# A change to a kernel

A Trainium2 kernel in raw Bass. Each change is traced through the code before it is run; then its result is given, and at the end why.

## The inputs

From the reference program:

~~~python
D_MODEL = 1024
BATCH = 1
SEQ = 1024
DEPTH = 1
DEC_BATCH = 8
DEC_SEQ = 4
PAST_LEN = 4096
PAGE_SIZE = 128
MIX_ATTN = D_MODEL // 2
N_HEADS = 8
HEAD_DIM = MIX_ATTN // N_HEADS
N_KV_HEADS = 2
GROUP = N_HEADS // N_KV_HEADS
CONV_CH = D_MODEL - MIX_ATTN
CONV_W = 31
CMP_BLOCK = 32
CMP_STRIDE = 16
CMP_HID = 2 * HEAD_DIM
SLC_BLOCK = 64
TOP_K = 16
WINDOW = 512
Q_BLOCK = 128
D_FF = 4 * D_MODEL
PLE_DIM = 256
Q_COLS = N_HEADS * HEAD_DIM
KV_COLS = 2 * N_KV_HEADS * HEAD_DIM
GATE_COLS = 3 * N_HEADS
CONV_COLS = 2 * CONV_CH
N_IN = Q_COLS + 3 * KV_COLS + GATE_COLS + CONV_COLS
EPS = 1e-6
NEG = -1e30
FORCE_BONUS = 1e4
kernel_name = "nsa_conformer_parallel_heads_step"
F32 = jnp.float32
~~~

The reference program's inputs, by name, type and shape:

~~~text
x_prompt: float32 [1, 1024, 1024]
x_sample: float32 [8, 4, 1024]
p_prompt: float32 [1, 1, 1024, 256]
p_sample: float32 [1, 8, 4, 256]
cache_cmp_kv: float32 [1, 320, 128, 2, 2, 64]
cache_slc_kv: float32 [1, 320, 128, 2, 2, 64]
cache_win_kv: float32 [1, 8, 512, 2, 2, 64]
state_conv: float32 [1, 8, 30, 512]
page_table: int32 [8, 32]
g_attn: float32 [1, 1024]
w_in: float32 [1, 1024, 2328]
w_cmp1: float32 [1, 2, 32, 64, 128]
w_cmp2: float32 [1, 2, 128, 64]
pe_cmp: float32 [1, 2, 32, 64]
conv_w: float32 [1, 31, 512]
conv_b: float32 [1, 512]
ln_conv_g: float32 [1, 512]
ln_conv_b: float32 [1, 512]
w_out: float32 [1, 1024, 1024]
g_mlp: float32 [1, 1024]
w_up: float32 [1, 1024, 4096]
w_down: float32 [1, 4096, 1024]
g_ple: float32 [1, 1024]
w_ple: float32 [1, 256, 1024]
w_ple_gate: float32 [1, 1024, 1024]
g_final: float32 [1024]
~~~

## The kernel

This version passes the check below. Parts that the changes do not touch are left out, as marked.

~~~python
from contextlib import ExitStack
import concourse.bass as bass
from concourse import mybir
ALU = mybir.AluOpType
ACT = mybir.ActivationFunctionType
AX_X = mybir.AxisListType.X
F32 = mybir.dt.float32
F32R = mybir.dt.float32r
I32 = mybir.dt.int32
ds = bass.ds
P = 128
D = 1024
KT = D // P
T = 1024
QB = T // P
B, NEW = 8, 4
SR = B * NEW
R = T + SR
NCH = 3
CH = R // NCH
PAST, PAGE = 4096, 128
NPG = PAST // PAGE
N_POOL = 320
H, KVH, G, DH = 8, 2, 4, 64
# ... lines 25 to 37 left out
EPS = 1e-6
# ... lines 39 to 44 left out
def after(eng, sem, n):
    if n > 0:
        eng.wait_ge(sem, n)
# ... lines 48 to 52 left out
    def at(self, name, shape, dtype, offset):
        return self.nc.alloc_sbuf_tensor_at(name, shape, dtype, offset=self.base + offset)
    def sem(self, name):
        s = self.nc.alloc_semaphore(name=name)
        self.sems.append(s)
        return s
# ... lines 59 to 70 left out
SMALL_OFF = VCS_OFF + 8 * K1
AREA = 58 * K1
def build_program(nc, a):
    with ExitStack() as ctx:
        c = Chip(nc, ctx)
        c.a = a
        small = [SMALL_OFF]
        def keep(name, shape, dtype=F32):
            n = 4
            for s in shape[1:]:
                n *= s
            off = small[0]
            small[0] += -(-n // 32) * 32
            assert small[0] <= AREA
# ... lines 85 to 91 stand in the diff
        c.slope = keep("slope", [P, H])
        c.qscale = keep("qscale", [P, PAIRS])
        c.neg_slope = keep("neg_slope", [P, H])
# ... lines 95 to 104 stand in the diff
        c.VcS = c.at("VcS", [P, 2, B, P], F32, VCS_OFF)
        front(c)
        c.clear_semaphores(c.stored)
        rest(c)
        return c
class Weights:
    def __init__(self, c, name, off, raw_slots=1, nk=KT, split_off=None):
        self.c, self.nk, self.raw_slots = c, nk, raw_slots
        self.raw = [c.at(f"{name}_raw{s}", [P, nk, P], F32, off + 512 * nk * s) for s in range(raw_slots)]
# ... lines 114 to 122 left out
    def load(self, sp, t, s, parts):
        rs = s % self.raw_slots
        after(sp, self.lo_ready, t - self.raw_slots + 1)
        for index, src in parts:
            sp.dma_start(self.raw[rs][index], src).then_inc(self.loaded[rs], 16)
    def split_hi(self, act, t, s, n_parts, nk=None):
# ... lines 129 to 133 left out
        self.c.nc.scalar.activation(self.hi[s][:, 0:nk, :], self.raw[rs][:, 0:nk, :], ACT.Copy).then_inc(self.hi_ready, 1)
# ... lines 135 to 139 left out
    def multiply(self, pe, t, s, ps, xhi, xlo, nk=None, before=None, between=None):
# ... lines 141 to 157 left out
def three(ap):
    return ap.rearrange("p (j n) -> p j n", n=CH)
# ... lines 160 to 173 left out
NR = QB + 1
# ... lines 175 to 202 left out
def front(c):
# ... lines 204 to 245 left out
    raw = [c.at(f"raw{s}", [P, 4, 8 * DH], F32, raw_at[s]) for s in range(4)]
# ... lines 247 to 266 left out
    c.S = [c.at(f"S{i}", [P, KVH, width_of(i)], F32, S_OFF + 2 * S_PLACE[i]) for i in range(2)]
# ... lines 268 to 295 left out
    zeroed, qb_ready, gate_kept, g_moved = c.sem("sampled_zeroed"), c.sem("qb_ready"), c.sem("gate_kept"), c.sem("gates_moved")
    alo_read, q_out, c.q_back = c.sem("a_lo_read"), c.sem("q_spilled"), c.sem("q_back")
    w1_late, w1_loaded, w1_hi, w1_lo, w2_loaded = c.sem("w1_late_loaded"), [c.sem("w1_loaded0"), c.sem("w1_loaded1")], c.sem("w1_hi"), c.sem("w1_lo"), c.sem("w2_loaded")
    raw_loaded = [[c.sem(f"raw_loaded_{queue}{s}") for s in range(4)] for queue in ("sp", "pool")]
# ... lines 300 to 309 left out
    with (nc.psum_tensor("ps_a", [P, 512], F32) as ps_a, nc.psum_tensor("ps_b", [P, 512], F32) as ps_b,
          nc.psum_tensor("ps_p1", [P, NCH, 512], F32) as ps1, nc.psum_tensor("ps_p0", [P, NCH, 512], F32) as ps0, nc.Block() as block):
        ps = (ps0, ps1)
        small = (ps_a, ps_b)
# ... lines 314 to 320 left out
        def load_quad(eng, engine_type, part, g):
# ... lines 322 to 333 left out
            if g == 0:
                pages = [cp_pages[n:n + 1] for n in range(4 * part, 4 * part + 4)]
            else:
# ... lines 337 to 339 left out
                pages = [cs_pages[ds(page, 1)] for page in at]
            for n, page in enumerate(pages):
                half, i = n % 2, 2 * part + n // 2
                eng.dma_start(raw[s][DH * half:DH * half + DH, i, :], page.rearrange("o q f -> (o q) f")).then_inc(raw_loaded[0 if g < 2 else part][s], 16)
        @block.sync
        def _(sp):
# ... lines 346 to 414 left out
            for e in range(3):
                sp.dma_start(c.gate_s[:, :, e], g_dram[e].rearrange("g p -> p g"), allow_slow_non_contiguous=True).then_inc(g_moved, 16)
            for g in range(7, 1 + NQD * B):
                load_quad(sp, mybir.EngineType.SP, 0, g)
            sp.wait_ge(relaid_ready, NQD * B)
# ... lines 420 to 424 left out
        def _(pool):
            nc.gpsimd.memset(c.ident[:], 0.0).then_inc(made, 1)
            nc.gpsimd.memset(c.ones[:], 1.0).then_inc(made, 1)
            nc.gpsimd.memset(c.eps[:], EPS).then_inc(made, 1)
# ... lines 429 to 440 left out
            nc.gpsimd.memset(c.QB[:], 0.0).then_inc(zeroed, 1)
# ... lines 442 to 448 left out
            pool.dma_start(c.pages[0:1, :], a["page_table"].rearrange("(o b) n -> o (b n)", o=1)).then_inc(pages_loaded, 16)
# ... lines 450 to 520 left out
        def _(act):
# ... lines 522 to 532 left out
            def high(r):
                n = n_rows(r)
                for half in range(2):
                    act.wait_ge(turned[half], aux(f"xn{r}") + 1)
                    nc.scalar.activation(Ahi[:, 4 * half:4 * half + 4, P * r:P * r + n], small[half][:, 0:4 * n].rearrange("p (k n) -> p k n", n=n),
                                         ACT.Copy).then_inc(x_hi, 1)
# ... lines 539 to 585 left out
            def silu(n, k):
                if n in SILU_UNITS and k % 2 == 1:
                    act.wait_ge(ln_scaled, NCH)
                    t = 2 * SILU_UNITS.index(n) + k // 2
                    nc.scalar.activation(c.y[:, t, :], c.y[:, t, :], ACT.Silu, bias=c.conv_v[:, 2, t:t + 1],
                                         scale=c.conv_v[:, 1, t:t + 1]).then_inc(ln_done, 1)
# ... lines 592 to 608 left out
            def rooted(r):
# ... lines 610 to 681 left out
            def gelu(n):
# ... lines 683 to 691 left out
                nc.scalar.activation(hid[:, n % 2, 0:w], ps_h[n % 2][:, 0:w], ACT.Gelu_apprx_tanh,
                                     bias=c.pe_bias[:, cc:cc + 1]).then_inc(gelu_done, 1)
# ... lines 694 to 958 left out
        def _(dve):
# ... lines 960 to 981 left out
            def scale(r):
# ... lines 983 to 1100 left out
            def keep(n):
                b, ch = UNITS[n]
                dve.wait_ge(l2_done, n + 1)
                head = slice(DH * (ch % 2), DH * (ch % 2) + DH)
                if b is None:
                    if ch == 0:
                        V_.tensor_copy(c.KcP[:], ps_o[n % 2][:, 0:64]).then_inc(l2_kept, 1)
                    else:
                        V_.tensor_copy(c.VcP[0:64, :], ps_o[n % 2][0:64, 0:P]).then_inc(l2_kept, 1)
                elif ch < 2:
                    V_.tensor_copy(c.KcS[head, b, :], ps_o[n % 2][head, 0:NC]).then_inc(l2_kept, 1)
                else:
                    V_.tensor_copy(c.VcS[:, :, b, head], ps_o[n % 2][:, 0:2 * DH].rearrange("p (f d) -> p f d", d=DH)).then_inc(l2_kept, 1)
            def norm(n):
                j, step = divmod(n - FIRST_NORM, 3)
                if 0 <= j < NCH:
                    part = slice(CH * j, CH * j + CH)
                    def added(x, at):
# ... lines 1119 to 1152 left out
            def value_weights_low(half):
                dve.wait_ge(w1_hi, 2 + half)
                js = slice(8 * half, 8 * half + 8)
                raw = (w1early[:], w1raw[1][:, js, :])[half]
# ... lines 1157 to 1257 left out
class NextNorm:
    def __init__(self, c, name, gain, x_ready, sq, before=0):
        self.c, self.gain, self.sq = c, gain, sq
        self.x_ready, self.before = x_ready, before
# ... lines 1262 to 1264 left out
        self.added = c.sem(f"{name}_sq_added")
    def act(self, act, j, s):
# ... lines 1267 to 1270 left out
        nc.scalar.activation(c.Ahi2[:, ds(j, 1), :].rearrange("p o r -> p (o r)"), x, ACT.Copy,
                             scale=c.gains[:, self.gain, ds(j, 1)]).then_inc(self.hi, 1)
# ... lines 1273 to 1290 left out
        self.summed, self.stat = c.sem(f"{name}_summed"), c.sem(f"{name}_stat")
# ... lines 1292 to 1345 left out
S_OFF = AREA + 76032
PT_OFF = S_OFF + 38400
RAW_OFF = AREA + 143616
# ... lines 1349 to 1355 left out
RAW_PLACE = (AREA + 8192, RAW_OFF, HIY_OFF, HIY_OFF + 8192, AREA)
def attend(c, ps):
    nc, a = c.nc, c.a
    S = c.S + [c.at(f"S{i}", [P, KVH, width_of(i)], F32, S_OFF + 2 * S_PLACE[i]) for i in range(2, QB)]
# ... lines 1360 to 1364 left out
    raw = [c.at(f"s_raw{s}", [P, 8, 256], F32, RAW_PLACE[s]) for s in range(5)]
# ... lines 1366 to 1403 left out
        at = branch_columns(i)
        return [(1, k, at[1][0] + P * k) for k in range(i + 1)] + [(2, k, at[2][0] + P * (k - w0)) for k in range(w0, i + 1)] + [(0, 0, 0)]
    BLOCKS = [blocks_of(i) for g, i in UNITS]
# ... lines 1407 to 1423 left out
        return next((z for z in range(NZ) if START[z] + after_start == st), None)
    def weighed_at(st):
        return next((z for z in range(NZ) if START[z] + (4 if place(z) == 0 else 3) == st), None)
    def chosen_at(st, after_start):
        return next((gr for gr in range(2) if CHOOSE[gr] + after_start == st), None)
    def joined_at(st, after_start):
        return next((gr for gr in range(2) if START[NQ + (NQ + 1) * gr] + after_start == st), None)
# ... lines 1431 to 1490 left out
    def on_sp(sp):
        for h in range(2 * NZ):
# ... lines 1493 to 1495 left out
            for bb in (2 * (h % 2), 2 * (h % 2) + 1):
# ... lines 1497 to 1499 left out
                else:
                    _, pages = nc.values_load_multi_w_load_instructions(
# ... lines 1502 to 1504 left out
    def on_pool(pool):
# ... lines 1506 to 1513 left out
        def bias(z):
# ... lines 1515 to 1539 left out
    def on_pe(pe):
        def bank(t):
# ... lines 1542 to 1565 left out
        def turn(k):
            n, b0 = groups[k]
            blocks = BLOCKS[n][b0:b0 + 2]
# ... lines 1569 to 1686 left out
    def on_act(act):
# ... lines 1688 to 1699 left out
        def bank(t):
            act.wait_ge(t_done, turn_no[t] + 1)
            return ps_T[:, turn_no[t] % 3, :]
        def keep(k):
            w = 2 * P * len(BLOCKS[groups[k][0]][groups[k][1]:groups[k][1] + 2])
            nc.scalar.activation(PTs[k % 4][:, 0:w], bank(("p", k))[:, 0:w], ACT.Copy).then_inc(kept[0], 1)
        def keep_keys(z, bb):
            nc.scalar.activation(KT_[bb][:], bank(("k", z, bb)), ACT.Copy).then_inc(kept[0], 1)
        def keep_weights(z):
            nc.scalar.activation(PTq[:].rearrange("p j r -> p (j r)"), bank(("q", z)), ACT.Copy).then_inc(kept[0], 1)
            if place(z) < 2:
                w = P * (3 if place(z) == 0 else 1)
                nc.scalar.activation(PTn[:].rearrange("p j r -> p (j r)")[:, 0:w], bank(("n", z))[:, 0:w], ACT.Copy).then_inc(kept[0], 1)
        def keep_o(n):
            g, i = UNITS[n]
            act.wait_ge(pv_done, n + 1)
            nc.scalar.activation(c.mixA[:, g, P * i:P * i + P], ps_O[:, 0:P], ACT.Copy).then_inc(o_kept, 1)
        def quad_exps(z):
# ... lines 1718 to 1720 left out
            if place(z) < 2:
                e = 1 - place(z)
                x = Snew[:, e, 0:SR]
                nc.scalar.activation(x, x, ACT.Exp, bias=shift, scale=slope, accum_out=part_sum[:, z % 2, 1:2]).then_inc(sx_done, 1)
            else:
                nc.scalar.activation(alpha[:, z % 2:z % 2 + 1], mx[:, place(z) - 1:place(z)], ACT.Exp, bias=shift, scale=slope).then_inc(sx_done, 1)
            nc.scalar.activation(Ss[z % 2][:], Ss[z % 2][:], ACT.Exp, bias=shift, scale=slope, accum_out=part_sum[:, z % 2, 0:1]).then_inc(sx_done, 1)
        late = []
        for n in range(NU):
            for j, share in enumerate(with_step(n)):
# ... lines 1731 to 1749 left out
                if gr is not None:
                    act.wait_ge(cmp_ready, gr + 1)
                    nc.scalar.activation(Pc[:], Pc[:], ACT.Exp, bias=nm[:, 2:3], scale=c.row_slope[:, 0:1], accum_out=csum[:, 0:1]).then_inc(cmp_exp, 1)
# ... lines 1753 to 1756 left out
                if k is not None:
                    if k == 0:
                        act.wait_ge(t_done, turn_no["o", NZ - 2] + 1)
                    nc.scalar.activation(c.y_hi[:, k, :], c.y[:, k, :], ACT.Copy).then_inc(c.mix_hi, 1)
# ... lines 1761 to 1764 left out
        for g in range(PAIRS):
# ... lines 1766 to 1768 left out
            nc.scalar.activation(c.mix_hi_part[:, g, :], c.mixA[:, g, :], ACT.Copy).then_inc(c.mix_hi, 1)
    def on_dve(dve):
        V_ = nc.vector
# ... lines 1772 to 1776 left out
        def bank(t):
# ... lines 1778 to 1808 left out
        def keep(k):
            w = 2 * P * len(BLOCKS[groups[k][0]][groups[k][1]:groups[k][1] + 2])
            V_.tensor_copy(PTs[k % 4][:, 0:w], bank(("p", k))[:, 0:w]).then_inc(kept[1], 1)
        def keep_keys(z, bb):
            V_.tensor_copy(KT_[bb][:], bank(("k", z, bb))).then_inc(kept[1], 1)
# ... lines 1814 to 1828 left out
        def choose(gr):
            V_.tensor_tensor(score[:, 0:64], bank(("i", gr))[:, 0:64], bonus[:, 0:64], ALU.add).then_inc(kept[1], 1)
# ... lines 1831 to 1936 left out
HID_OFF = AREA
# ... lines 1938 to 1951 left out
    with nc.psum_tensor("ps", [P, 8, 512], F32) as ps, nc.Block() as block:
# ... lines 1953 to 1972 left out
                on_dve(dve)
HALF = R // 2
HC = HALF // 2
# ... lines 1976 to 1982 stand in the diff
        def blocks(name, off, width):
            n = 4 * KH * width
            return (c.at(f"{name}_hi", [P, KH, width], F32R, off), c.at(f"{name}_lo", [P, KH, width], F32R, off + n),
                    c.at(f"{name}_sum", [P, KH, width], F32, off + n))
        self.a11 = blocks("a11", S_OFF, HALF)
# ... lines 1988 to 1994 stand in the diff
        self.s3_sum, self.s3_hi, self.s3_lo = c.sem("s3_sum"), c.sem("s3_hi"), c.sem("s3_lo")
        self.s1_part, self.s1_sum, self.s1_hi, self.s1_lo = c.sem("s1_part"), c.sem("s1_sum"), c.sem("s1_hi"), c.sem("s1_lo")
        self.s2_sum, self.s2_hi, self.s2_lo = c.sem("s2_sum"), c.sem("s2_hi"), c.sem("s2_lo")
        self.s4_sum, self.s4_hi, self.s4_lo = c.sem("s4_sum"), c.sem("s4_hi"), c.sem("s4_lo")
    def g(self, j):
        return self.c.gains[:, self.gain, j:j + 1]
    def x(self, j, half):
        return self.c.xT[:, j, HALF * half:HALF * half + HALF]
    def act(self, act, j):
        nc, m = self.c.nc, j // 2
        act.wait_ge(self.x_ready, j + 1)
        if j % 2:
            nc.scalar.activation(self.a2[0][:, m, :], self.c.xT[:, j, :], ACT.Copy, scale=self.g(j)).then_inc(self.hi, 1)
        else:
            nc.scalar.activation(self.a11[0][:, m, :], self.x(j, 0), ACT.Copy, scale=self.g(j)).then_inc(self.hi, 1)
        after(act, self.added, j - 1)
        nc.scalar.activation(self.sq[j % 2][:], self.c.xT[:, j, :], ACT.Square).then_inc(self.sq_ready, 1)
        if j % 2 == 0:
            act.wait_ge(self.s3_sum, m + 1)
            nc.scalar.activation(self.s3[0][:, m, :], self.s3[2][:, m, :], ACT.Copy, scale=self.g(j)).then_inc(self.s3_hi, 1)
    def dve(self, dve, j):
        V_, m = self.c.nc.vector, j // 2
# ... lines 2017 to 2024 left out
        V_.scalar_tensor_tensor(out=self.a11[1][:, m, :], in0=self.x(j, 0), scalar=self.g(j), in1=self.a11[0][:, m, :].bitcast(F32),
                                op0=ALU.mult, op1=ALU.subtract).then_inc(self.lo, 1)
        dve.wait_ge(self.s3_hi, m + 1)
        V_.scalar_tensor_tensor(out=self.s3[1][:, m, :], in0=self.s3[2][:, m, :], scalar=self.g(j), in1=self.s3[0][:, m, :].bitcast(F32),
                                op0=ALU.mult, op1=ALU.subtract).then_inc(self.s3_lo, 1)
    def pool(self, pool, j):
        c, nc = self.c, self.c.nc
        pool.wait_ge(self.sq_ready, j + 1)
        if j == 0:
            nc.gpsimd.tensor_tensor(c.rstd[:], self.sq[0][:], c.eps[:].to_broadcast([P, R]), ALU.add).then_inc(self.added, 1)
        else:
            pool.wait_ge(self.added, j)
            nc.gpsimd.tensor_tensor(c.rstd[:], c.rstd[:], self.sq[j % 2][:], ALU.add).then_inc(self.added, 1)
def out_projection(c, ps):
# ... lines 2039 to 2042 left out
    sq = [c.at(f"sq_o{s}", [P, R], F32, AREA + 33792 + 4224 * s) for s in range(2)]
    W = c.W_out
    N = HalfOperands(c, 1, W.free, sq)
    c.N_out = N
# ... lines 2047 to 2053 stand in the diff
        for t in range(KT):
            n = slice(t * P, t * P + P)
            W.load(sp, t, t % 2, [((slice(0, DH), slice(0, PAIRS)), heads[0, :, :, n]), ((slice(DH, P), slice(0, PAIRS)), heads[1, :, :, n]),
                                  ((slice(0, P), slice(PAIRS, KT)), conv[:, :, n])])
            if t == 1:
                sp.wait_ge(c.mix_lo, CT)
                sp.dma_start(c.xT[:, 0:CT, :].rearrange("p k r -> p (k r)"), c.x_spill[:, 0:CT * R]).then_inc(x_back, 16)
                sp.wait_ge(c.pv_done, c.n_units)
                sp.wait_ge(c.bank_kept[1], c.sampled_kept)
# ... lines 2063 to 2069 stand in the diff
            W.split_lo(pool, t, t % 2)
            N.pool(pool, t - 2)
        N.pool(pool, KT - 2)
# ... lines 2073 to 2077 left out
    def on_pe(pe):
        for t in range(KT):
# ... lines 2080 to 2087 left out
            for n, k in enumerate(K_ORDER):
                if t == 0:
                    pe.wait_ge(c.mix_lo, n + 1)
                for m, (w, x) in enumerate(((W.hi, hi), (W.hi, lo), (W.lo, hi))):
                    for j in range(NCH):
                        mm = nc.tensor.matmul(banks[t % 2][:, j, 0:CH], w[t % 2][:, k, :], x(k)[:, CH * j:CH * j + CH],
                                              start=(n == 0 and m == 0), stop=(n == KT - 1 and m == 2))
                if t == KT - 1 and n == CT - 1:
                    mm.then_inc(c.y_used, 1)
            mm.then_inc(W.done, 1)
    def add_rows(dve, t):
        dve.wait_ge(W.done, t + 1)
        nc.vector.tensor_tensor(three(c.xT[:, t, :]), banks[t % 2][:, :, 0:CH], three(c.xT[:, t, :]), ALU.add).then_inc(W.free, 1)
    def on_dve(dve):
        dve.wait_ge(x_back, 32)
        for t in range(KT - 1):
            add_rows(dve, t)
# ... lines 2105 to 2111 stand in the diff
NS_UP = len(PRODUCTS)
def hidden_up(c, ps):
# ... lines 2114 to 2126 stand in the diff
    t3, t2_part, t2, t4, t1 = c.sem("t3_made"), c.sem("t2_part"), c.sem("t2_made"), c.sem("t4_made"), c.sem("t1_made")
    p1_kept, p7_kept = c.sem("p1_kept"), c.sem("p7_kept")
    u2, u3, u4 = c.sem("u2_made"), c.sem("u3_made"), c.sem("u4_made")
# ... lines 2130 to 2141 stand in the diff
    def raw_there(eng, n):
        eng.wait_ge(raw_loaded[n % 2], 16 * (n // 2 + 1))
    def on_sp(sp):
        def pair(n):
# ... lines 2146 to 2149 left out
            else:
                sp.wait_ge(lo_ready, AT[n - 2, "p3"] + 1)
            sp.dma_start(raw[n % 2][:], up[:, :, 2 * P * n:2 * P * n + 2 * P]).then_inc(raw_loaded[n % 2], 16)
        def store(n, half):
# ... lines 2154 to 2157 left out
            sp.dma_start(c.h_dram[2 * n + half], (cs1, cs2)[half][:]).then_inc(h_stored[half], 16)
# ... lines 2159 to 2167 left out
        c.store_hidden = store
    def on_pool(pool):
# ... lines 2170 to 2175 left out
        def third(n):
            pool.wait_ge(p7_kept, n + 1)
            pool.wait_ge(u2, n + 1)
            after(pool, h_stored[0], 16 * n)
            nc.gpsimd.tensor_tensor(cs1[:, HALF:R], tmp2[:], tmp7[:], ALU.add).then_inc(u3, 1)
        def lower_right(n):
            pool.wait_ge(c12, n + 1)
            nc.gpsimd.tensor_tensor(cs2[:, HALF:R], cs2[:, HALF:R], tmp7[:], ALU.add).then_inc(c22, 1)
        for s in range(3):
            low(s)
        N.pool(pool, KT - 1)
# ... lines 2187 to 2193 stand in the diff
                lower_right(n)
        third(NP - 1)
        c.lower_right = lower_right
    def on_act(act):
        def high(s):
            n, kind = PRODUCTS[s]
            if s >= 4:
                act.wait_ge(done, s - 3)
            elif s < 2:
                act.wait_ge(before.done, KT - 1)
            else:
                act.wait_ge(before.done, KT)
            if kind in ("p1", "p2", "p3"):
                raw_there(act, n)
                src = block(n, int(kind != "p1"), int(kind == "p3"))
            elif kind == "p6":
                act.wait_ge(t2, n + 1)
                src = t2_neg[:]
            else:
                act.wait_ge({"p7": t3, "p4": t4, "p5": t1}[kind], n + 1)
                src = w_sum[s % 4][:]
# ... lines 2215 to 2222 stand in the diff
            nc.scalar.activation(two(tmp7[:]), region(n, "p7"), ACT.Copy).then_inc(p7_kept, 1)
        def square(n, half):
            act.wait_ge((r1, r2)[half], n + 1)
            x = (cs1, cs2)[half]
            nc.scalar.activation(x[:], x[:], ACT.Square).then_inc((h1, h2)[half], 1)
        def s1_part(m):
            nc.scalar.activation(N.s1[2][:, m, :], N.x(2 * m, 1), ACT.Copy, scale=N.g(2 * m)).then_inc(N.s1_part, 1)
        def operand_high(ops, made, ready, m):
            act.wait_ge(made, m + 1)
            nc.scalar.activation(ops[0][:, m, :], ops[2][:, m, :], ACT.Copy).then_inc(ready, 1)
# ... lines 2233 to 2267 stand in the diff
            n, kind = PRODUCTS[s - 4]
            if kind == "p1":
                keep_p1(n)
            elif kind == "p7":
                keep_p7(n)
            high(s)
            if kind == "p5" and n:
                square(n, 0)
            elif kind == "p2" and n >= 2:
                square(n - 1, 1)
        c.keep_p7, c.square_hidden = keep_p7, square
# ... lines 2279 to 2285 stand in the diff
                if first is not None:
                    first(k)
                for m in range(2):
                    for j in range(2):
                        nc.tensor.matmul(ps[:, bank + j, 0:HC], w_hi[s % 4][:, k, :], ops[m][:, k, c0 + HC * j:c0 + HC * j + HC],
                                         start=(k == 0 and m == 0), stop=False)
            pe.wait_ge(lo_ready, s + 1)
            for k in range(KH):
                for j in range(2):
                    mm = nc.tensor.matmul(ps[:, bank + j, 0:HC], w_lo[s % 4][:, k, :], ops[0][:, k, c0 + HC * j:c0 + HC * j + HC],
                                          start=False, stop=(k == KH - 1))
            mm.then_inc(done, 1)
        def mean_squares():
            pe.wait_ge(N.added, KT)
            pe.wait_ge(p7_kept, 1)
            pe.wait_ge(c11, 1)
            for j in range(NCH):
                mm = nc.tensor.matmul(ps[:, 2 + j, 0:CH], c.ones[:], c.rstd[:, CH * j:CH * j + CH], start=True, stop=True)
            mm.then_inc(summed, 1)
# ... lines 2305 to 2307 left out
        pe.wait_ge(N.s3_lo, KH)
        product(1)
        pe.wait_ge(before.free, KT)
        product(2, lambda k: pe.wait_ge(N.lo, 2 * k + 2))
        pe.wait_ge(c.o_kept, c.n_units)
# ... lines 2313 to 2321 stand in the diff
    def on_dve(dve):
        V_ = nc.vector
        def slot(n, kind):
            s = AT[n, kind]
# ... lines 2326 to 2332 left out
        def make_t3(n):
            raw_there(dve, n)
            V_.tensor_tensor(slot(n, "p7"), block(n, 1, 1), block(n, 0, 1), ALU.subtract).then_inc(t3, 1)
        def make_t2(n):
            raw_there(dve, n)
            if n:
                dve.wait_ge(lo_ready, AT[n - 1, "p6"] + 1)
# ... lines 2340 to 2342 left out
        def make_t4(n):
            dve.wait_ge(t2, n + 1)
            V_.tensor_tensor(slot(n, "p4"), block(n, 1, 0), t2_neg[:], ALU.add).then_inc(t4, 1)
        def make_t1(n):
            V_.tensor_tensor(slot(n, "p5"), block(n, 0, 1), block(n, 0, 0), ALU.subtract).then_inc(t1, 1)
        def upper_left(n):
# ... lines 2349 to 2360 stand in the diff
            after(dve, h_stored[1], 16 * n)
            V_.tensor_tensor(two(cs2[:, HALF:R]), region(n, "p5"), two(tmp2[:]), ALU.add).then_inc(u4, 1)
        def lower_left(n):
            dve.wait_ge(done, AT[n, "p4"] + 1)
            dve.wait_ge(u3, n + 1)
            V_.tensor_tensor(two(cs1[:, HALF:R]), region(n, "p4"), two(cs1[:, HALF:R]), ALU.add).then_inc(c21, 1)
        def upper_right(n):
            dve.wait_ge(done, AT[n, "p3"] + 1)
            dve.wait_ge(u4, n + 1)
            V_.tensor_tensor(two(cs2[:, 0:HALF]), region(n, "p3"), two(cs2[:, HALF:R]), ALU.add).then_inc(c12, 1)
        def rectify(n, half):
            if half == 0:
                dve.wait_ge(c11, n + 1)
# ... lines 2374 to 2378 left out
            V_.scalar_tensor_tensor(out=x, in0=x, scalar=0.0, in1=c.rstd[:] if n else x, op0=ALU.max, op1=ALU.mult).then_inc((r1, r2)[half], 1)
        def s1_sum(m):
            dve.wait_ge(N.s1_part, m + 1)
            x = N.s1[2][:, m, :]
            V_.scalar_tensor_tensor(out=x, in0=N.x(2 * m + 1, 1), scalar=N.g(2 * m + 1), in1=x, op0=ALU.mult, op1=ALU.add).then_inc(N.s1_sum, 1)
        def s2_sum(m):
            dve.wait_ge(N.s1_sum, m + 1)
            V_.scalar_tensor_tensor(out=N.s2[2][:, m, :], in0=N.x(2 * m, 0), scalar=N.g(2 * m), in1=N.s1[2][:, m, :],
                                    op0=ALU.mult, op1=ALU.subtract).then_inc(N.s2_sum, 1)
        def s4_sum(m):
            dve.wait_ge(N.s2_sum, m + 1)
            V_.scalar_tensor_tensor(out=N.s4[2][:, m, :], in0=N.x(2 * m + 1, 0), scalar=N.g(2 * m + 1), in1=N.s2[2][:, m, :],
                                    op0=ALU.mult, op1=ALU.add).then_inc(N.s4_sum, 1)
# ... lines 2392 to 2432 stand in the diff
        upper_right(0)
        make_t4(1)
        make_t1(1)
# ... lines 2436 to 2441 left out
        dve.wait_ge(inverse, NCH)
# ... lines 2443 to 2446 left out
        for n in range(2, NP):
# ... lines 2448 to 2451 left out
            make_t1(n)
            rectify(n - 1, 1)
            second(n)
            if n + 1 < NP:
# ... lines 2456 to 2459 left out
        c.last_pair = lower_left, rectify, fourth, upper_right
    c.up_done, c.up_lo, c.h_stored, c.consumed = done, lo_ready, h_stored, consumed
    return on_sp, on_pool, on_act, on_pe, on_dve
# ... lines 2463 to 2469 stand in the diff
def hidden_down(c, ps):
    nc, a = c.nc, c.a
    NF = FF // P
    Hhi = [c.at(f"Hhi{i}", [P, R], F32R, F_PLACE[i]) for i in range(NF)]
    Hlo = [c.at(f"Hlo{i}", [P, R], F32R, F_PLACE[i] + 4224) for i in range(NF)]
    Hraw = [c.at(f"Hraw{i}", [P, R], F32, F_PLACE[i] + 4224) for i in range(NF)]
    sq = [c.at(f"sq{s}", [P, R], F32, HID_OFF + 67584 + 4224 * s) for s in range(2)]
    down = a["w_down"].rearrange("o (k p) n -> p (o k) n", p=P)
    W = Weights(c, "wd", RAW_OFF, 2, KT, KCS_OFF)
    N = NextNorm(c, "m", 2, W.free, sq, N_DOWN - KT)
# ... lines 2480 to 2490 left out
    h_part, h_scaled, h_hi, h_lo = c.sem("h_part"), c.sem("h_scaled"), c.sem("h_hi"), c.sem("h_lo")
# ... lines 2492 to 2495 left out
    def on_sp(sp):
        def weights(t):
# ... lines 2498 to 2500 left out
            for i, f in enumerate(F_ORDER[F_FIRST[g]:F_FIRST[g] + GROUPS[g]]):
# ... lines 2502 to 2505 left out
            for i, f, n in runs:
                sp.dma_start(W.raw[t % 2][:, i:i + n, :], down[:, f:f + n, P * j:P * j + P]).then_inc(W.loaded[t % 2], 16)
        def hidden(i):
            f = F_ORDER[i]
            sp.wait_ge(c.h_stored[f % 2], 16 * (f // 2 + 1))
# ... lines 2511 to 2517 stand in the diff
            elif i < 24:
                sp.wait_ge(W.done, KT)
# ... lines 2520 to 2522 left out
        sp.wait_ge(c.up_lo, AT[NP - 2, "p3"] + 1)
        weights(0)
        weights(1)
        c.store_hidden(NP - 2, 0)
        hidden(0)
        hidden(1)
        c.store_hidden(NP - 2, 1)
        for i in range(2, 8):
            hidden(i)
# ... lines 2532 to 2541 stand in the diff
                sp.wait_ge(W.done, N_DOWN - KT)
                sp.dma_start(p_rows[:], a["p_prompt"].rearrange("o b (r p) f -> p (o b r) f", p=P)).then_inc(p_loaded, 16)
# ... lines 2544 to 2562 left out
    def on_act(act):
        def weights_high(t):
            nk = GROUPS[tiles[t][0]]
            act.wait_ge(W.loaded[t % 2], loaded_by(t))
            if t < 2:
                act.wait_ge(c.up_done, AT[NP - 1, ("p4", "p3")[t]] + 1)
            after(act, W.done, t - 1)
            nc.scalar.activation(W.hi[t % 2][:, 0:nk, :], W.raw[t % 2][:, 0:nk, :], ACT.Copy).then_inc(W.hi_ready, 1)
        def hidden_high(i):
# ... lines 2572 to 2574 left out
            nc.scalar.activation(Hhi[i][:], Hraw[i][:], ACT.Copy).then_inc(h_hi, 1)
        hidden_high(0)
        hidden_high(1)
        c.keep_p7(NP - 1)
        hidden_high(2)
        weights_high(0)
        hidden_high(3)
        c.square_hidden(NP - 1, 0)
# ... lines 2583 to 2592 stand in the diff
                N.act(act, t - 2 - (N_DOWN - KT), t % 2)
        for s in range(2):
            N.act(act, KT - 2 + s, s)
            lead.act(act, s)
    def on_pe(pe):
        def turn_p(q):
            if q == 0:
                pe.wait_ge(p_loaded, 32)
            after(pe, c.p_kept, q - 1)
# ... lines 2602 to 2607 left out
        for t, (g, j) in enumerate(tiles):
            if t == 0:
                pe.wait_ge(c.consumed["p7"], NP)
                pe.wait_ge(c.consumed["p4"], NP)
            elif t == 1:
                pe.wait_ge(c.consumed["p5"], NP)
                pe.wait_ge(c.consumed["p3"], NP)
# ... lines 2615 to 2623 left out
    def on_dve(dve):
        V_ = nc.vector
# ... lines 2626 to 2629 left out
        def scale_hidden(i):
            n = UNSCALED.index(i)
            dve.wait_ge(h_loaded[i % 8], 16 * (i // 8 + 1))
            V_.tensor_tensor(Hraw[i][:], Hraw[i][:], c.rstd[:], ALU.mult).then_inc(h_part, 1)
            dve.wait_ge(h_part, n + 1)
            V_.tensor_tensor(Hraw[i][:], Hraw[i][:], c.rstd[:], ALU.mult).then_inc(h_scaled, 1)
# ... lines 2636 to 2653 left out
        for t, (g, j) in enumerate(tiles):
# ... lines 2655 to 2663 left out
            V_.tensor_tensor(x, banks[t % 2][:, :, 0:CH], x, ALU.add).then_inc(W.free, 1)
# ... lines 2665 to 2674 left out
def embedding(c, ps):
# ... lines 2676 to 2681 left out
    rstd = c.at("rstd_ple", [P, R], F32, HID_OFF + 58880)
# ... lines 2683 to 2685 left out
    W, before, ssq, sq = c.W_ple, c.W_mlp, c.rstd, c.sq
# ... lines 2687 to 2698 left out
    TURN_BANKS, SUM_BANK = (1, 5, 3), 2
    LATE_BANKS = {6: 0, 7: 4, 8: 6}
# ... lines 2701 to 2734 left out
    def on_pool(pool):
        def add(n):
# ... lines 2737 to 2740 left out
            if n in (0, KT):
                if n == 0:
                    pool.wait_ge(rms.stat, NCH)
                nc.gpsimd.tensor_tensor(x, s, c.eps[:].to_broadcast([P, width(n)]), ALU.add).then_inc(ssq_added, 1)
# ... lines 2745 to 2755 left out
    def on_act(act):
        def high(t):
            last = max(n for n in range(NUSE) if USES[n][2] == t - 2)
            act.wait_ge(W.loaded[t % 2], 16 * (t // 2 + 1))
            act.wait_ge(g_done, last + 1)
            nc.scalar.activation(W.hi[t % 2][:], W.raw[t % 2][:], ACT.Copy).then_inc(W.hi_ready, 1)
# ... lines 2762 to 2765 left out
        def next_norm(n):
# ... lines 2767 to 2774 left out
            nc.scalar.activation(x, x, ACT.Copy, scale=c.gains[:, 3, r:r + 1]).then_inc(x_scaled, 1)
        def roots(part):
            for r0, r1, n in ((0, 6, P),) if part == 0 else ((6, QB, P), (QB, NR, SR)):
                act.wait_ge(stat, 1 if part == 0 else 5)
                nc.scalar.activation(rs[0:n, r0:r1], rs[0:n, r0:r1], ACT.Sqrt).then_inc(stat, 1)
        def row(r):
# ... lines 2781 to 2785 left out
            nc.scalar.activation(rows[r % 4][0:n, 0:512], ps[0:n, TURN_BANKS[2 * r % 3] if r < 6 else LATE_BANKS[r], :], ACT.Copy, scale=rs[0:n, r:r + 1]).then_inc(kept_a, 1)
        act.wait_ge(c.p_kept, 5)
        nc.scalar.activation(Phi[:], c.pT[:], ACT.Copy).then_inc(p_hi, 1)
        act.wait_ge(c.ple_loaded, 16)
        act.wait_ge(before.done, c.n_down)
        nc.scalar.activation(plw_hi[:], c.ple_raw[:], ACT.Copy).then_inc(plw_split, 1)
# ... lines 2792 to 2809 left out
    def on_pe(pe):
# ... lines 2811 to 2882 left out
        def turn_late(r, k):
            bank = LATE_BANKS[r] if k < 4 else TURN_BANKS[r - 6]
# ... lines 2885 to 2902 left out
    def on_dve(dve):
        V_ = nc.vector
        def gated(n):
            dve.wait_ge(g_done, n + 1)
            after(dve, x_added, n - 1)
            V_.tensor_tensor(cut(n, sg[n % 2][:, 0:width(n)]), pieces(n, gate_banks(n)), cut(n, rstd[:, columns(n)]), ALU.mult).then_inc(g_read, 1)
# ... lines 2909 to 2916 left out
        def stats(part):
            dve.wait_ge(stat_done, part + 1)
            blocks = ((0, 6, P),) if part == 0 else ((6, QB, P), (QB, NR, SR))
            for r0, r1, n in blocks:
                V_.tensor_scalar(rs[0:n, r0:r1], ps[0:n, SUM_BANK, r0:r1], 1.0 / D, EPS, ALU.mult, ALU.add).then_inc(stat, 1)
# ... lines 2922 to 2934 left out
        for n in range(NUSE):
            if n >= KT + 1 and n - 1 < KT + 6:
                t = n - 1
                dve.wait_ge(W.hi_ready, t + 1)
                V_.tensor_tensor(W.lo[t % 2][:], W.raw[t % 2][:], W.hi[t % 2][:].bitcast(F32), ALU.subtract).then_inc(W.lo_ready, 1)
# ... lines 2940 to 2976 left out
~~~

## The check

Each version is built for the chip and then run in the instruction-level simulator with its race detector on. The run must end, and the outputs must be finite and agree with the reference within bounds. A version can fail by a data race, a semaphore race, a deadlock, NaN or inf, wrong values, a read of memory that it has not written, or a refusal by the build. The simulator fills memory that was never written with NaN and refuses most reads of bytes that still belong to an earlier tile.

## Change 1, to the kernel above

~~~diff
--- before.py
+++ after.py
@@ -85,7 +85,6 @@
             return c.at(name, shape, dtype, off)
         c.ident = keep("ident", [P, P])
         c.ones = keep("ones", [P, P])
-        c.pages = keep("pages", [1, B * NPG], I32)
         c.gains = keep("gains", [P, 4, KT])
         c.conv_w = keep("conv_w", [P, CT, CW])
         c.conv_v = keep("conv_v", [P, 3, CT])
@@ -95,10 +94,13 @@
         c.neg_row_slope = keep("neg_row_slope", [P, 1])
         c.row_slope = keep("row_slope", [P, 1])
         c.pe_bias = keep("pe_bias", [P, 2])
+        c.gate_s = keep("gate_s", [P, 2, 3])
+        c.eps = keep("eps", [P, 1])
+        c.eps_col = keep("eps_col", [P, 1])
+        c.dead_off = small[0]
+        c.pages = keep("pages", [1, B * NPG], I32)
         c.gate_p = keep("gate_p", [P, QB, 3 * H])
-        c.gate_s = keep("gate_s", [P, 2, 3])
         c.QB = keep("QB", [P, B, 32])
-        c.eps = keep("eps", [P, 1])
         c.xT = c.at("xT", [P, KT, R], F32, XT_OFF)
         c.rstd = c.at("rstd", [P, R], F32, RSTD_OFF)
         c.KcS = c.at("KcS", [P, B, 256], F32, KCS_OFF)
@@ -1976,7 +1978,8 @@
 KH = KT // 2
 NP = FF // P // 2
 A2_OFF = S_OFF + 33792
-Z_OFF = AREA + 50688
+Z_OFF = AREA + 16896
+S2_OFF = AREA + 59136
 class HalfOperands:
     def __init__(self, c, gain, x_ready, sq):
         self.c, self.gain, self.sq, self.x_ready = c, gain, sq, x_ready
@@ -1988,7 +1991,7 @@
         self.s3 = blocks("s3", S_OFF + 16896, HALF)
         self.a2 = blocks("a2", A2_OFF, R)
         self.s1 = blocks("s1", AREA, HALF)
-        self.s2 = blocks("s2", AREA + 16896, HALF)
+        self.s2 = blocks("s2", S2_OFF, HALF)
         self.s4 = blocks("s4", AREA + 33792, HALF)
         self.hi, self.lo = c.sem("op_hi_ready"), c.sem("op_lo_ready")
         self.sq_ready, self.added = c.sem("op_sq_ready"), c.sem("op_sq_added")
@@ -2047,7 +2050,7 @@
     c.y_used = c.sem("y_used")
     heads = a["w_out"][0, 0:H * DH, :].rearrange("(e i d) n -> e d i n", e=KVH, d=DH)
     conv = a["w_out"][0, H * DH:, :].rearrange("(k p) n -> p k n", p=P)
-    zeroed = c.sem("zeroed")
+    zeroed = c.zeroed = c.sem("zeroed")
     banks = (ps[:, 0:3, :], ps[:, 4:7, :])
     def on_sp(sp):
         sp.wait_ge(c.t_done, c.slot_free)
@@ -2063,7 +2066,8 @@
                 sp.dma_start(c.xT[:, CT:KT, :].rearrange("p k r -> p (k r)"), c.x_spill[:, CT * R:KT * R]).then_inc(x_back, 16)
     def on_pool(pool):
         nc.gpsimd.memset(c.eps[:], 0.0).then_inc(zeroed, 1)
-        pool.wait_ge(zeroed, 1)
+        nc.gpsimd.memset(c.eps_col[:], EPS).then_inc(zeroed, 1)
+        pool.wait_ge(zeroed, 2)
         W.split_lo(pool, 0, 0)
         W.split_lo(pool, 1, 1)
         for t in range(2, KT):
@@ -2105,7 +2109,8 @@
             N.dve(dve, t)
     c.add_out_rows = add_rows
     return on_sp, on_pool, on_act, on_pe, on_dve
-FIRST_PRODUCTS = [(0, "p1"), (0, "p7"), (0, "p2"), (0, "p4"), (0, "p5"), (0, "p6"), (1, "p1"), (0, "p3")]
+FIRST_PRODUCTS = [(0, "p1"), (0, "p7"), (0, "p2"), (0, "p4"), (1, "p1"), (0, "p5"), (0, "p6"), (0, "p3")]
+FIRST_BANKS = (0, 1, 2, 3, 0, 1, 2)
 KINDS = ("p1", "p2", "p6", "p7", "p4", "p5", "p3")
 PRODUCTS = FIRST_PRODUCTS + [(n, kind) for n in range(1, NP) for kind in KINDS if (n, kind) != (1, "p1")]
 AT = {p: s for s, p in enumerate(PRODUCTS)}
@@ -2114,13 +2119,14 @@
     nc, a = c.nc, c.a
     N, before = c.N_out, c.W_out
     up = a["w_up"].rearrange("o (k p) n -> p (o k) n", p=P)
-    raw = [c.at(f"up_raw{s}", [P, KT, 2 * P], F32, (RAW_OFF, Z_OFF + 16832)[s]) for s in range(2)]
+    raw = [c.at(f"up_raw{s}", [P, KT, 2 * P], F32, (RAW_OFF, AREA + 50688)[s]) for s in range(2)]
     w_hi = [c.at(f"up_hi{s}", [P, KH, P], F32R, KCS_OFF + 2048 * s) for s in range(4)]
     w_lo = [c.at(f"up_lo{s}", [P, KH, P], F32R, KCS_OFF + 8192 + 2048 * s) for s in range(4)]
     w_sum = [c.at(f"up_sum{s}", [P, KH, P], F32, KCS_OFF + 8192 + 2048 * s) for s in range(4)]
     cs1, cs2 = c.at("cs1", [P, R], F32, Z_OFF), c.at("cs2", [P, R], F32, Z_OFF + 4224)
     t2_neg = c.at("t2_neg", [P, KH, P], F32, Z_OFF + 8448)
-    tmp1, tmp2, tmp7 = [c.at(f"tmp{n}", [P, HALF], F32, Z_OFF + 10496 + 2112 * i) for i, n in enumerate((1, 2, 7))]
+    tmp1 = [c.at(f"tmp1_{s}", [P, HALF], F32, (Z_OFF + 10496, c.dead_off)[s]) for s in range(2)]
+    tmp2, tmp7 = [c.at(f"tmp{n}", [P, HALF], F32, Z_OFF + 12608 + 2112 * i) for i, n in enumerate((2, 7))]
     c.h_dram = nc.dram_tensor("hidden", [FF // P, P, R], F32, kind="Internal").ap()
     raw_loaded = [c.sem(f"up_raw_loaded{s}") for s in range(2)]
     hi_ready, lo_ready, done = c.sem("up_hi_ready"), c.sem("up_lo_ready"), c.sem("up_done")
@@ -2130,12 +2136,16 @@
     c11, c21, c12, c22 = c.sem("c11_made"), c.sem("c21_made"), c.sem("c12_made"), c.sem("c22_made")
     r1, r2, h1, h2 = c.sem("r1_made"), c.sem("r2_made"), c.sem("h1_made"), c.sem("h2_made")
     h_stored = [c.sem("h1_stored"), c.sem("h2_stored")]
-    summed, mean_ready, rooted, inverse = c.sem("n1_summed"), c.sem("n1_mean"), c.sem("n1_root"), c.sem("n1_inverse")
+    summed, rooted, inverse = c.sem("n1_summed"), c.sem("n1_root"), c.sem("n1_inverse")
     consumed = {"p1": p1_kept, "p2": c11, "p6": u2, "p7": p7_kept, "p4": c21, "p5": u4, "p3": c12}
     def block(n, row, col):
         return raw[n % 2][:].rearrange("p (k e) f -> p k e f", e=2)[:, :, row, P * col:P * col + P]
+    def bank_of(s):
+        return 2 * (FIRST_BANKS[s] if s < 7 else (s - 7) % 4)
+    def product_before(s):
+        return next(x for x in range(s - 1, -1, -1) if bank_of(x) == bank_of(s))
     def region(n, kind):
-        bank = 2 * (AT[n, kind] % 4)
+        bank = bank_of(AT[n, kind])
         return ps[:, bank:bank + 2, 0:HC]
     def two(ap):
         return ap.rearrange("p (j n) -> p j n", n=HC)
@@ -2187,7 +2197,9 @@
         low(3)
         for s in range(4, NS_UP):
             n, kind = PRODUCTS[s - 4]
-            if kind == ("p7" if n else "p6"):
+            if s == AT[0, "p6"] + 3:
+                third(0)
+            elif kind == "p7" and n:
                 third(n)
             low(s)
             if kind == "p3":
@@ -2215,8 +2227,9 @@
             nc.scalar.activation(w_hi[s % 4][:], src, ACT.Copy).then_inc(hi_ready, 1)
         def keep_p1(n):
             act.wait_ge(done, AT[n, "p1"] + 1)
-            after(act, u2, n)
-            nc.scalar.activation(two(tmp1[:]), region(n, "p1"), ACT.Copy).then_inc(p1_kept, 1)
+            after(act, u2, n - 1)
+            after(act, c11, n - 1)
+            nc.scalar.activation(two(tmp1[n % 2][:]), region(n, "p1"), ACT.Copy).then_inc(p1_kept, 1)
         def keep_p7(n):
             act.wait_ge(done, AT[n, "p7"] + 1)
             after(act, c22, n)
@@ -2233,35 +2246,35 @@
         s1_high = lambda m: operand_high(N.s1, N.s1_sum, N.s1_hi, m)
         s2_high = lambda m: operand_high(N.s2, N.s2_sum, N.s2_hi, m)
         s4_high = lambda m: operand_high(N.s4, N.s4_sum, N.s4_hi, m)
+        high(0)
+        high(1)
         act.wait_ge(c.y_used, 1)
         for m in range(3):
             s1_part(m)
-        high(0)
         for m in range(3):
             s1_high(m)
-        high(1)
+        for m in range(3):
+            s2_high(m)
         high(2)
         N.act(act, KT - 1)
         s1_part(3)
         high(3)
         keep_p1(0)
+        s1_high(3)
+        s2_high(3)
+        keep_p7(0)
         high(4)
-        s2_high(0)
-        keep_p7(0)
-        s2_high(1)
-        s2_high(2)
-        s1_high(3)
+        act.wait_ge(N.added, KT)
+        for m in range(KH):
+            s4_high(m)
         high(5)
-        s2_high(3)
         high(6)
-        s4_high(0)
+        act.wait_ge(summed, 1)
+        act.wait_ge(c.zeroed, 2)
+        nc.scalar.activation(three(c.rstd[:]), ps[:, 2:2 + NCH, 0:CH], ACT.Sqrt, bias=c.eps_col[:, 0:1], scale=1.0 / D).then_inc(rooted, 1)
         high(7)
-        for m in range(1, KH):
-            s4_high(m)
+        keep_p1(1)
         high(8)
-        act.wait_ge(mean_ready, 1)
-        nc.scalar.activation(c.rstd[:], c.rstd[:], ACT.Sqrt).then_inc(rooted, 1)
-        keep_p1(1)
         high(9)
         high(10)
         for s in range(11, NS_UP):
@@ -2279,7 +2292,7 @@
     def on_pe(pe):
         def product(s, first=None):
             n, kind = PRODUCTS[s]
-            bank = 2 * (s % 4)
+            bank = bank_of(s)
             ops, c0 = {"p1": (N.a11, 0), "p2": (N.a2, 0), "p4": (N.a2, HALF), "p7": (N.s3, 0), "p5": (N.s1, 0), "p6": (N.s2, 0), "p3": (N.s4, 0)}[kind]
             pe.wait_ge(hi_ready, s + 1)
             for k in range(KH):
@@ -2313,9 +2326,9 @@
         product(3)
         mean_squares()
         for s in range(4, NS_UP):
-            n, kind = PRODUCTS[s - 4]
+            n, kind = PRODUCTS[product_before(s)]
             if s == 5:
-                pe.wait_ge(mean_ready, 1)
+                pe.wait_ge(rooted, 1)
             pe.wait_ge(consumed[kind], n + 1)
             made = {(0, "p5"): N.s1_lo, (0, "p6"): N.s2_lo, (0, "p3"): N.s4_lo}.get(PRODUCTS[s])
             product(s, made and (lambda k: pe.wait_ge(made, k + 1)))
@@ -2349,12 +2362,12 @@
             dve.wait_ge(done, AT[n, "p2"] + 1)
             dve.wait_ge(p1_kept, n + 1)
             after(dve, h_stored[0], 16 * n)
-            V_.tensor_tensor(two(cs1[:, 0:HALF]), region(n, "p2"), two(tmp1[:]), ALU.add).then_inc(c11, 1)
+            V_.tensor_tensor(two(cs1[:, 0:HALF]), region(n, "p2"), two(tmp1[n % 2][:]), ALU.add).then_inc(c11, 1)
         def second(n):
             dve.wait_ge(done, AT[n, "p6"] + 1)
             dve.wait_ge(p1_kept, n + 1)
             after(dve, u3, n)
-            V_.tensor_tensor(two(tmp2[:]), region(n, "p6"), two(tmp1[:]), ALU.add).then_inc(u2, 1)
+            V_.tensor_tensor(two(tmp2[:]), region(n, "p6"), two(tmp1[n % 2][:]), ALU.add).then_inc(u2, 1)
         def fourth(n):
             dve.wait_ge(done, AT[n, "p5"] + 1)
             dve.wait_ge(u2, n + 1)
@@ -2392,41 +2405,35 @@
         def operand_low(ops, high, ready, m):
             dve.wait_ge(high, m + 1)
             V_.tensor_tensor(ops[1][:, m, :], ops[2][:, m, :], ops[0][:, m, :].bitcast(F32), ALU.subtract).then_inc(ready, 1)
-        def mean_square():
-            dve.wait_ge(summed, 1)
-            V_.tensor_scalar(three(c.rstd[:]), ps[:, 2:2 + NCH, 0:CH], 1.0 / D, EPS, ALU.mult, ALU.add).then_inc(mean_ready, 1)
         def invert(j):
             dve.wait_ge(rooted, 1)
             x = c.rstd[:, CH * j:CH * j + CH]
             V_.reciprocal(x, x).then_inc(inverse, 1)
-        dve.wait_ge(c.y_used, 1)
+        make_t3(0)
         for m in range(3):
             s1_sum(m)
-        make_t3(0)
+        for m in range(3):
+            s2_sum(m)
+        for m in range(3):
+            operand_low(N.s1, N.s1_hi, N.s1_lo, m)
+        c.add_out_rows(dve, KT - 1)
         make_t2(0)
-        c.add_out_rows(dve, KT - 1)
         make_t4(0)
-        s2_sum(0)
-        s2_sum(1)
         N.dve(dve, KT - 1)
-        make_t1(0)
-        s2_sum(2)
         s1_sum(3)
         s2_sum(3)
-        for m in range(KH):
-            operand_low(N.s1, N.s1_hi, N.s1_lo, m)
+        operand_low(N.s1, N.s1_hi, N.s1_lo, 3)
         upper_left(0)
-        mean_square()
         for m in range(KH):
             s4_sum(m)
+        make_t1(0)
+        for m in range(KH):
             operand_low(N.s2, N.s2_hi, N.s2_lo, m)
+        for m in range(KH):
+            operand_low(N.s4, N.s4_hi, N.s4_lo, m)
         second(0)
-        operand_low(N.s4, N.s4_hi, N.s4_lo, 0)
-        operand_low(N.s4, N.s4_hi, N.s4_lo, 1)
         lower_left(0)
         fourth(0)
-        operand_low(N.s4, N.s4_hi, N.s4_lo, 2)
-        operand_low(N.s4, N.s4_hi, N.s4_lo, 3)
         make_t2(1)
         make_t3(1)
         rectify(0, 0)
@@ -2463,7 +2470,7 @@
 GROUPS = (8, 8, 8, 4, 4)
 F_FIRST = (0, 8, 16, 24, 28)
 F_ORDER = tuple(range(2, 10)) + (0, 1) + tuple(range(10, FF // P))
-F_PLACE = ([S_OFF + 8448 * i for i in range(8)] + [AREA + 8448 * i for i in range(8)] + [S_OFF + 8448 * i for i in range(8)]
+F_PLACE = ([S_OFF + 8448 * i for i in range(8)] + [AREA + 8448 * i for i in (0, 1, 4, 5, 6, 7, 2, 3)] + [S_OFF + 8448 * i for i in range(8)]
            + [AREA + 8448 * i for i in (0, 1, 5, 6, 2, 3, 4, 7)])
 UNSCALED = (F_ORDER.index(0), F_ORDER.index(1))
 N_DOWN = len(GROUPS) * KT
@@ -2511,7 +2518,7 @@
             if i < 8:
                 sp.wait_ge(c.up_done, AT[NP - 1, "p1" if i < 2 else "p7" if i < 4 else "p4"] + 1)
             elif i < 16:
-                sp.wait_ge(c.up_done, AT[NP - 1, "p5" if i < 10 else "p6" if i < 12 else "p3"] + 1)
+                sp.wait_ge(c.up_done, AT[NP - 1, "p5" if i < 10 else "p3"] + 1)
                 if i >= 14:
                     for half in range(2):
                         sp.wait_ge(c.h_stored[half], 16 * NP)
@@ -2532,10 +2539,11 @@
         weights(2)
         c.store_hidden(NP - 1, 0)
         weights(3)
-        c.store_hidden(NP - 1, 1)
         for t, (g, j) in enumerate(tiles):
             if t >= 4:
                 weights(t)
+            if t == 4:
+                c.store_hidden(NP - 1, 1)
             if ahead(g, j) is not None:
                 hidden(ahead(g, j))
             if t == N_DOWN - KT + 2:
@@ -2583,10 +2591,11 @@
         for i in range(4, 8):
             hidden_high(i)
         weights_high(1)
-        c.square_hidden(NP - 1, 1)
         for t, (g, j) in enumerate(tiles):
             if t >= 2:
                 weights_high(t)
+            if t == 3:
+                c.square_hidden(NP - 1, 1)
             if ahead(g, j) is not None:
                 hidden_high(ahead(g, j))
             if t - 2 >= N_DOWN - KT:
~~~

### Trace

1. Hunks in order.
- Small area: `gate_s`, `eps` move ahead of `dead_off`; `eps_col` is new; `pages`, `gate_p`, `QB` come last.
- `Z_OFF` becomes AREA+16896; `S2_OFF` = AREA+59136 holds `s2`.
- Pool: memset of `eps_col`, `zeroed` counts to 2.
- `FIRST_PRODUCTS` reordered, with `FIRST_BANKS`, `bank_of`, `product_before`.
- up_raw1 moves to AREA+50688; `tmp1` gets two slots, the second at `dead_off`.
- `mean_ready` goes; ACT takes the root straight from PSUM.
- Pool's condition for `third(0)` is rewritten; ACT and DVE openings are reordered; the DVE wait on `y_used` goes.
- `F_PLACE`, the waits in `hidden`, and the last store and square move.

2. Small-area bytes, padded to 32. Before: 512+512+1024+128+512+64, six of 32, 768+32+1024+32 = 4800. After: 4832. The named tensors xT 33792, rstd 4224, KcS and VcS 8192 each sum to 54400, and AREA is 59392 if K1 is 1024. Packed tightly that leaves 4992, so 160 bytes remain. The offset lines are left out, but growth is one 32-byte entry.

3. Does `tmp1_1` fit over dead bytes? It needs 2112; `pages`, `gate_p` and `QB` give 1024+768+1024 = 2816. First write is `keep_p1(1)`, behind `done` ≥ 5. The PE reaches that product after every output-projection matmul, and those consume attention's results, to which pages, gates and QB lead. The exact last reads are left out; the dependence runs through `c.o_kept` and `mix_lo`.

4. Is `eps_col` written before read? Pool does `memset(c.eps_col[:], EPS).then_inc(zeroed, 1)`; ACT does `act.wait_ge(c.zeroed, 2)`, which needs both increments. A [P,1] bias is a legal ACTIVATE operand, and ACT may read PSUM. The formula is sqrt(sum/D + EPS), as before.

5. New AREA map: s1 0..16896; Z 16896..33728 (cs1, cs2 4224 each, t2_neg 2048, tmp1_0, tmp2, tmp7 2112 each: 16832); s4 33792..50688; raw1 50688..58880; s2 59136..76032 = `S_OFF`. Nothing overlaps.

6. `sq` sits at 33792..42240, the same bytes as s4's high half. `s4_high` is now preceded by `act.wait_ge(N.added, KT)`, so Pool has read every square. `s4_sum` writes 42240 upward, clear of `sq`.

7. Banks. s=0..6 use pairs 0,1,2,3,0,1,2; s=7 onward (s-7)%4. Mean squares write banks 2,3,4: p7's pair (waits `p7_kept` 1) and p2's bank 4 (waits `c11` 1). Predecessors:
- s=4 (1,p1) after s=0: `p1_kept` 1.
- s=5 (0,p5) after p7, plus `rooted` 1, which frees banks 2..4 for s=6 too.
- s=7 after s=4: `p1_kept` 2.
- s=8 after p5: u4. s=9 after p6: u2. s=10 after s=3 p4: c21. s=11 after s=7: c12.
- From then on the distance is 4. `region` uses the same function, so readers match.
While ACT reads 2..4, PE can only be in product 4, banks 0,1. No conflict.

8. `tmp1` rotation: `keep_p1(n)` waits u2 ≥ n-1 and c11 ≥ n-1, which says both readers of n-2 finished. For n=2, both ≥ 1. Last, n=15: both ≥ 14. Holds.

9. Deadlock, opening. DVE `make_t3(0)` needs raw 0 (and the left-out slot wait). ACT: high(0), high(1) need `before.done` 7 and t3. Then `y_used`, `s1_part`; DVE `s1_sum`, `s2_sum`; ACT `s1_high`, `s2_high`; DVE lows for m<3, then row 7. ACT high(2), `N.act(7)`, `s1_part(3)`, high(3) needing t4, which DVE makes before `N.dve(7)`. `s1_high(3)` needs `s1_sum(3)`, after `N.dve(7)`, already fed. `keep_p7(0)` needs product 1. DVE `upper_left(0)` needs product 2 and `p1_kept`. No cycle.

10. Deadlock, middle. ACT's `s4_high` needs `s4_sum`, after `upper_left(0)`; high(5) needs `make_t1(0)`; the root needs `summed`, which PE reaches before product 4. Pool's `third(0)` stands before low(9): it needs u2, thus product 6 and lows up to 6; low(8) needs high(8), `done` 5. ACT's high(9) needs `make_t2(1)`, behind `lower_left(0)`, which needs u3 from `third(0)`. It closes without high(9).

11. In-place order: s1's low overwrites its sum, and `s2_sum(m)` is issued first on DVE. All `s4_sum` precede s2's lows. High copies are waited for.

12. Question: PE may still be in the last output tile when `s2_sum(0..2)` and `s2_high(0..2)` write 59136..76032. They follow only `y_used` through `s1_part`. a11, s3 and a2 fill `S_OFF`..`RAW_OFF`, so the split y and mix operands (four blocks of 16896) must lie in AREA beside `sq`; 67584+8448 = 76032 exactly. Is 59136 y or mix? `HIY_OFF` is left out. Old `t2_neg` lay at Z_OFF+8448 = AREA+59136, and old DVE wrote it in `make_t2(0)` after `y_used` but before `add_out_rows(dve, KT - 1)`. Unless a left-out line of `make_t2` waits more, that block is y's and `y_used` frees it. The new order also moves `make_t2(0)` behind row 7, as Z would need if 16896 is mix.

13. Then raw1 at 50688 falls in the other block, possibly mix. The wait in `pair(1)` (lines 2146 to 2149) is left out and unchanged. If it is only `y_used`, the load would race; if `before.done` KT, not. The printed lines do not decide it.

14. Other Z writes: tmp1_0 by `keep_p1(0)` after `done` 1, cs1 after product 2: all past the projection, since MATMULs complete in order.

15. Down projection. Entries 8..15 use AREA slots 0,1,4,5,6,7,2,3. Slots 0,1 (s1) wait p5; 4..7 (s4, raw1, s2) wait p3, the last product; 2,3 (Z) go to i=14,15, which wait both `h_stored` at 16*NP. SP's last store moves to t=4, ahead of hidden(14) if `ahead` gives 8+j (left out). It needs ACT's square at t=3, behind `W.done` 2; PE's t=0,1 need neither the store nor the square. SP's weights(4) needs split 2 only. No cycle in the printed lines.

16. Forecast: every printed dependence closes. The riskiest access is the early write of s2 over AREA+59136, closed by `y_used` through `s1_part`, given the old place of `t2_neg`. The residual doubt is the unseen wait before raw1's load, which would show as a data race. A pass is expected.

Verdict before the run: it passes the check (chance of passing: 75 in 100).

### Result

The version failed with a data race.

~~~text
PsumBankConflict: PSUM bank conflict (core 0): DVE READ(ps) and the earlier PE WRITE(ps) both use PSUM bank 0, partitions 0-31, and nothing orders them: the earlier instruction is PE instruction #9348 and engine DVE is only synchronized with PE instructions through #9311.
Prior Instruction I-24262 :  PE Matmult wait:S[h_lo]>=7 out=[dt.float32@ps_set:[[4096, 128], [1, 352]]] in=[dt.float32r@Hhi6_10700_set:[[1056, 128], [1, 352]], dt.float32r@wd_hi0_10794_set+768:[[1024, 128], [1, 128]]] start_tensor_calc=False stop_tensor_calc=False tile_size=(128, 128) tile_position=(0, 0) 
Current Instruction I-29330 : DVE TensorTensor wait:S[u4_made]>=16 out=[dt.float32@cs2_10688_set:[[1056, 128], [1, 528]]] in=[dt.float32@ps_set:[[4096, 128], [512, 2], [1, 264]], dt.float32@cs2_10688_set+528:[[1056, 128], [1, 528]]] op=AluOpType.add  update:S[c12_made]++1
~~~

## Trying a fix

The message sets a TensorE write of bank 0, from the down projection (`Hhi6`, `wd_hi0`), against the DVE read that raises `c12_made` with `u4_made` at 16: `upper_right(15)`.

`PRODUCTS` has 8 + 15*7 - 1 = 112 entries, so the last p7, p4, p5, p3 are s = 108 to 111. Under `2 * (s % 4)` they began at banks 0, 2, 4, 6; `bank_of`'s `(s - 7) % 4` gives 2, 4, 6, 0. But `on_pe` in `hidden_down` still waits for p7 and p4 at t = 0, p5 and p3 at t = 1.

The first tile needs p3's and p7's banks consumed. The second, likely on banks 4 to 6, needs p4 and p5. Swapping two waits supplies this and keeps the bank rotation the change introduced.

~~~diff
--- before.py
+++ after.py
@@ -2618,8 +2618,8 @@
             if t == 0:
                 pe.wait_ge(c.consumed["p7"], NP)
-                pe.wait_ge(c.consumed["p4"], NP)
+                pe.wait_ge(c.consumed["p3"], NP)
             elif t == 1:
                 pe.wait_ge(c.consumed["p5"], NP)
-                pe.wait_ge(c.consumed["p3"], NP)
+                pe.wait_ge(c.consumed["p4"], NP)
             first = None
             if t == 0:
~~~

Tile 0 now follows the reads of banks 0 to 3, tile 1 those of banks 4 to 7. The earlier wait for `c12` could close a cycle only if `upper_right(15)` depended on tile 0. The message shows DVE ordered after PE only through #9311, 37 instructions before the reported matmul, which fits the last hidden product. The remaining risk is a later fault in the moved hidden slots or last store; their printed waits appear sufficient. Chance of passing: 85 in 100.

The patched version passed the check.

The pass confirms that the swapped waits order p3's read before tile 0; it tests neither line alone and was not run on a chip. The patch cures the fault and keeps the new bank rotation. Under that rotation tile 0 has to follow `upper_right(15)`, since both use bank 0. The tile 1 wait for p5 is now implied, since `upper_right` waits for `u4`. That tile 0 uses banks 0 to 2 and tile 1 banks 4 to 6 rests on left-out lines; the message shows only bank 0.

## Why change 1 failed

The rule that decides the case comes from the code: a phase that reuses `ps` must wait for the last reader of each bank it writes. Waits named by product kind supply that only while the last product of each kind stays in banks that no tile before its wait writes.

Before the change, the wait for `c.consumed["p3"]` at `t == 1` was early enough, because p3 ended in the high banks, which tile 0 does not write.

A chip could be harmed too (not run), since nothing orders the two accesses. In the order the message gives, the p3 product is overwritten before it is read. If the accesses overlap, the Trainium skill's PSUM page gives `PSUM_COLLISION` with wrong data.

The trace in hindsight. Step 7 is true but stops early. "From then on the distance is 4. `region` uses the same function, so readers match" is true inside `hidden_up`, but the numbering was never run to its last trip, nor carried to the next user of the same `ps`.

Step 15 reached the down projection and said "PE's t=0,1 need neither the store nor the square". That is true, but for those tiles it looked at stores and squares only and did not open the waits that PE does have there, which name the old holders of the banks.

Evaluating `(111 - 7) % 4` = 0 beside them shows p3 in banks 0-1 with no wait for its read in front of tile 0. The printed `banks[t % 2]` use and the `ps[:, 0:3, :]` split in `out_projection` made the low banks the likely target.

Step 16's "every printed dependence closes" is therefore false: the wait on p3 is printed, and it comes a tile too late. The race doubted in step 13 was at raw1's load in SBUF, a different place; the patched version leaves that load untouched and passes.

To carry over. When a change renumbers which PSUM bank each product uses, compute the banks of the last products and compare them with the waits of the next phase that reuses those banks; waits named by product kind silently assume the old numbering.
